# Small bias and sink loads issued from the sync queue with their preparation moved into the first FFN body, and the projection filler steps of the window mixer respaced

A Trainium2 kernel in raw Bass, reviewed for correctness before it was run.

## The reference

~~~python
import math
import jax, jax.numpy as jnp
from jax import lax
import numpy as np
D_MODEL = 1024
BATCH = 1
SEQ = 512
DEPTH = 2
CHUNK = 64
N_MIXERS = 3
N_FOX = len(range(0, DEPTH, N_MIXERS))
N_SWA = len(range(1, DEPTH, N_MIXERS))
N_RWKV = len(range(2, DEPTH, N_MIXERS))
HEAD_DIM = 64
FOX_HEADS = D_MODEL // HEAD_DIM
FOX_QBLOCK = 128
SWA_Q_HEADS = D_MODEL // HEAD_DIM
SWA_GROUP = 8
SWA_KV_HEADS = SWA_Q_HEADS // SWA_GROUP
SWA_WINDOW = 128
SWA_BAND = SWA_WINDOW // CHUNK
SWA_QKV = (SWA_Q_HEADS + 2 * SWA_KV_HEADS) * HEAD_DIM
RWKV_HEADS = D_MODEL // HEAD_DIM
RWKV_DECAY_LORA = 64
RWKV_A_LORA = 64
RWKV_GATE_LORA = 128
RWKV_GN_EPS = 64e-5
D_FF = 2816
RMS_EPS = 1e-6
kernel_name = "hybrid_fox_swa_rwkv7_macaron"
F32 = jnp.float32
def rms_norm(x, g):
    xf = x.astype(F32)
    y = xf * lax.rsqrt(jnp.mean(xf * xf, axis=-1, keepdims=True) + RMS_EPS)
    return (y * g.astype(F32)).astype(x.dtype)
def swiglu(x, w_in, w_out):
    gate, up = jnp.split(x @ w_in, 2, axis=-1)
    return (jax.nn.silu(gate) * up) @ w_out
def fox_mixer(x, w_in, b_f, w_o):
    B, T, D = x.shape
    H, Dh, QB = FOX_HEADS, HEAD_DIM, FOX_QBLOCK
    proj = x @ w_in
    q, k, v, f_logit = jnp.split(proj, [D, 2 * D, 3 * D], axis=-1)
    to_heads = lambda t: t.reshape(B, T, H, Dh).transpose(0, 2, 1, 3)
    q, k, v = to_heads(q), to_heads(k), to_heads(v)
    log_f = jax.nn.log_sigmoid((f_logit + b_f).astype(F32))
    c = jnp.cumsum(log_f, axis=1).transpose(0, 2, 1)
    nb = T // QB
    q_blocks = q.reshape(B, H, nb, QB, Dh).transpose(2, 0, 1, 3, 4)
    c_blocks = c.reshape(B, H, nb, QB).transpose(2, 0, 1, 3)
    q_pos = jnp.arange(T).reshape(nb, QB)
    k_pos = jnp.arange(T)
    scale = HEAD_DIM ** -0.5
    def block(args):
        qb, cb, pb = args
        s = jnp.einsum('bhqd,bhkd->bhqk', qb, k, preferred_element_type=F32) * scale
        s = s + cb[..., None] - c[:, :, None, :]
        s = jnp.where(pb[:, None] >= k_pos[None, :], s, -jnp.inf)
        p = jax.nn.softmax(s, axis=-1)
        return jnp.einsum('bhqk,bhkd->bhqd', p.astype(v.dtype), v)
    o = lax.map(block, (q_blocks, c_blocks, q_pos))
    o = o.transpose(1, 0, 3, 2, 4).reshape(B, T, D)
    return (o @ w_o).astype(x.dtype)
def swa_mixer(x, w_in, b_in, sinks, w_o):
    B, T, D = x.shape
    Hkv, G, Dh = SWA_KV_HEADS, SWA_GROUP, HEAD_DIM
    proj = x @ w_in + b_in
    q, k, v = jnp.split(proj, [SWA_Q_HEADS * Dh, (SWA_Q_HEADS + Hkv) * Dh], axis=-1)
    nc = T // CHUNK
    q = q.reshape(B, nc, CHUNK, Hkv, G, Dh)
    k = k.reshape(B, nc, CHUNK, Hkv, Dh)
    v = v.reshape(B, nc, CHUNK, Hkv, Dh)
    def band(t):
        padded = jnp.pad(t, ((0, 0), (SWA_BAND - 1, 0), (0, 0), (0, 0), (0, 0)))
        return jnp.concatenate([padded[:, j:j + nc] for j in range(SWA_BAND)], axis=2)
    kb, vb = band(k), band(v)
    key_chunk = (jnp.arange(nc)[:, None] + (jnp.arange(SWA_BAND * CHUNK) // CHUNK)[None, :]
                 - (SWA_BAND - 1))
    valid = (key_chunk >= 0)[None, :, None, None, None, :]
    s = jnp.einsum('bnqhgd,bnkhd->bnhgqk', q, kb, preferred_element_type=F32) * (Dh ** -0.5)
    s = jnp.where(valid, s, -jnp.inf)
    sink = sinks.astype(F32).reshape(Hkv, G)[None, None, :, :, None, None]
    m = jnp.maximum(jnp.max(s, axis=-1, keepdims=True), sink)
    p = jnp.exp(s - m)
    p = p / (jnp.sum(p, axis=-1, keepdims=True) + jnp.exp(sink - m))
    o = jnp.einsum('bnhgqk,bnkhd->bnqhgd', p.astype(vb.dtype), vb).reshape(B, T, D)
    return (o @ w_o).astype(x.dtype)
def rwkv7_mixer(x, mu, w_rkv, w0, w1, w2, a0, a1, a2, g1, g2, k_k, k_a, r_k, gn_w, gn_b, w_o):
    B, T, D = x.shape
    H, N = RWKV_HEADS, HEAD_DIM
    xx = jnp.pad(x, ((0, 0), (1, 0), (0, 0)))[:, :-1] - x
    mix = lambda i: x + xx * mu[i]
    xrkv = jnp.stack([mix(0), mix(1), mix(2)])
    r, k, v = jnp.einsum('pbtd,pde->pbte', xrkv, w_rkv)
    xw, xa, xg = mix(3), mix(4), mix(5)
    w_log = -jax.nn.softplus(-(w0 + jnp.tanh(xw @ w1) @ w2).astype(F32)) - 0.5
    decay = jnp.exp(-jnp.exp(w_log))
    a = jax.nn.sigmoid((a0 + (xa @ a1) @ a2).astype(F32))
    g = jax.nn.sigmoid(xg @ g1) @ g2
    r, k, v = r.astype(F32), k.astype(F32), v.astype(F32)
    kk = (k * k_k.astype(F32)).reshape(B, T, H, N)
    kk = kk / jnp.maximum(jnp.sqrt(jnp.sum(kk * kk, axis=-1, keepdims=True)), 1e-12)
    k = k * (1.0 + (a - 1.0) * k_a.astype(F32))
    heads = lambda t: t.reshape(B, T, H, N)
    rh, kh, vh, ah, wh = heads(r), heads(k), heads(v), heads(a), heads(decay)
    a_vec, b_vec = -kk, kk * ah
    to_time = lambda t: jnp.moveaxis(t, 1, 0)
    def step(S, inp):
        rt, wt, kt, vt, at, bt = inp
        sa = jnp.einsum('bhvk,bhk->bhv', S, at)
        S = S * wt[:, :, None, :] + sa[..., None] * bt[:, :, None, :] + vt[..., None] * kt[:, :, None, :]
        return S, jnp.einsum('bhvk,bhk->bhv', S, rt)
    S0 = jnp.zeros((B, H, N, N), F32)
    _, y = lax.scan(step, S0, tuple(to_time(t) for t in (rh, wh, kh, vh, a_vec, b_vec)))
    y = jnp.moveaxis(y, 0, 1)
    mean = jnp.mean(y, axis=-1, keepdims=True)
    var = jnp.mean(jnp.square(y - mean), axis=-1, keepdims=True)
    y = (y - mean) * lax.rsqrt(var + RWKV_GN_EPS)
    y = y * gn_w.astype(F32).reshape(H, N) + gn_b.astype(F32).reshape(H, N)
    y = y + jnp.sum(rh * kh * r_k.astype(F32), axis=-1, keepdims=True) * vh
    y = y.reshape(B, T, D).astype(x.dtype) * g
    return (y @ w_o).astype(x.dtype)
def setup_inputs(seed: int = 0) -> dict:
    key = jax.random.key(seed)
    ks = iter(jax.random.split(key, 32))
    nrm = lambda shape, s: jax.random.normal(next(ks), shape, F32) * s
    uni = lambda shape, lo, hi: jax.random.uniform(next(ks), shape, F32, lo, hi)
    D, H = D_MODEL, FOX_HEADS
    return {
        "x": nrm((BATCH, SEQ, D), 1.0),
        "norm_g": 1.0 + nrm((DEPTH, 3, D), 0.02),
        "ffn_w_in": nrm((DEPTH, 2, D, 2 * D_FF), D ** -0.5),
        "ffn_w_out": nrm((DEPTH, 2, D_FF, D), D_FF ** -0.5),
        "fox_w_in": nrm((N_FOX, D, 3 * D + H), D ** -0.5),
        "fox_b_f": uni((N_FOX, H), 1.0, 4.0),
        "fox_w_o": nrm((N_FOX, D, D), D ** -0.5),
        "swa_w_in": nrm((N_SWA, D, SWA_QKV), D ** -0.5),
        "swa_b_in": nrm((N_SWA, SWA_QKV), 0.02),
        "swa_sinks": nrm((N_SWA, SWA_Q_HEADS), 1.0),
        "swa_w_o": nrm((N_SWA, D, D), D ** -0.5),
        "rwkv_mu": uni((N_RWKV, 6, D), 0.0, 1.0),
        "rwkv_w_rkv": nrm((N_RWKV, 3, D, D), D ** -0.5),
        "rwkv_w0": uni((N_RWKV, D), -6.0, -1.0),
        "rwkv_w1": nrm((N_RWKV, D, RWKV_DECAY_LORA), 0.1 * D ** -0.5),
        "rwkv_w2": nrm((N_RWKV, RWKV_DECAY_LORA, D), 0.1 * RWKV_DECAY_LORA ** -0.5),
        "rwkv_a0": nrm((N_RWKV, D), 0.1),
        "rwkv_a1": nrm((N_RWKV, D, RWKV_A_LORA), D ** -0.5),
        "rwkv_a2": nrm((N_RWKV, RWKV_A_LORA, D), 0.5 * RWKV_A_LORA ** -0.5),
        "rwkv_g1": nrm((N_RWKV, D, RWKV_GATE_LORA), D ** -0.5),
        "rwkv_g2": nrm((N_RWKV, RWKV_GATE_LORA, D), RWKV_GATE_LORA ** -0.5),
        "rwkv_k_k": 0.85 + nrm((N_RWKV, D), 0.05),
        "rwkv_k_a": 1.0 + nrm((N_RWKV, D), 0.05),
        "rwkv_r_k": nrm((N_RWKV, RWKV_HEADS, HEAD_DIM), 0.1),
        "rwkv_gn_w": 1.0 + nrm((N_RWKV, D), 0.02),
        "rwkv_gn_b": nrm((N_RWKV, D), 0.02),
        "rwkv_w_o": nrm((N_RWKV, D, D), D ** -0.5),
        "final_g": 1.0 + nrm((D,), 0.02),
    }
def reference(x, norm_g, ffn_w_in, ffn_w_out, fox_w_in, fox_b_f, fox_w_o,
              swa_w_in, swa_b_in, swa_sinks, swa_w_o,
              rwkv_mu, rwkv_w_rkv, rwkv_w0, rwkv_w1, rwkv_w2, rwkv_a0, rwkv_a1, rwkv_a2,
              rwkv_g1, rwkv_g2, rwkv_k_k, rwkv_k_a, rwkv_r_k, rwkv_gn_w, rwkv_gn_b, rwkv_w_o,
              final_g):
    h = x
    for i in range(DEPTH):
        kind, j = i % N_MIXERS, i // N_MIXERS
        h = h + 0.5 * swiglu(rms_norm(h, norm_g[i, 0]), ffn_w_in[i, 0], ffn_w_out[i, 0])
        u = rms_norm(h, norm_g[i, 1])
        if kind == 0:
            m = fox_mixer(u, fox_w_in[j], fox_b_f[j], fox_w_o[j])
        elif kind == 1:
            m = swa_mixer(u, swa_w_in[j], swa_b_in[j], swa_sinks[j], swa_w_o[j])
        else:
            m = rwkv7_mixer(u, rwkv_mu[j], rwkv_w_rkv[j], rwkv_w0[j], rwkv_w1[j], rwkv_w2[j],
                            rwkv_a0[j], rwkv_a1[j], rwkv_a2[j], rwkv_g1[j], rwkv_g2[j],
                            rwkv_k_k[j], rwkv_k_a[j], rwkv_r_k[j], rwkv_gn_w[j], rwkv_gn_b[j],
                            rwkv_w_o[j])
        h = h + m
        h = h + 0.5 * swiglu(rms_norm(h, norm_g[i, 2]), ffn_w_in[i, 1], ffn_w_out[i, 1])
    return rms_norm(h, final_g)
_drawn_inputs = setup_inputs
def setup_inputs(seed=0):
    import zlib
    import numpy as np
    out = dict(_drawn_inputs(seed))
    spreads = {}
    factors = {'norm_g': 2.794, 'swa_b_in': 3.353, 'swa_sinks': 8.0, 'final_g': 3.119}
    for name, (base, spread) in spreads.items():
        noise = np.random.default_rng([zlib.crc32(name.encode()), seed]).standard_normal(out[name].shape)
        drawn = base * np.exp(spread * noise) if base else spread * noise
        out[name] = __import__('jax').numpy.asarray(drawn.astype(out[name].dtype))
    for name, factor in factors.items():
        out[name] = (out[name] * factor).astype(out[name].dtype)
    return out
~~~

## The kernel before

This version passed the check below.

Parts that the change does not touch are left out, as marked.

~~~python
from contextlib import ExitStack
import numpy as np
import concourse.bass as bass
from concourse import mybir
F32 = mybir.dt.float32
F32R = mybir.dt.float32r
BF16 = mybir.dt.bfloat16
ALU = mybir.AluOpType
ACT = mybir.ActivationFunctionType
AX_X = mybir.AxisListType.X
P = 128
SEQ = 512
D = 1024
DFF = 2816
HEADS = 16
DH = 64
KV_HEADS = 2
TB = SEQ // P
KB = D // P
FB = DFF // P
PAIRS = HEADS // 2
RMS_EPS = 1e-6
QSCALE = DH ** -0.5
MASKED = -1e30
RAW = 4
SPLIT = 2
UNIT = 1024
LOOK = SPLIT
IN_BODIES = FB // 2
IN_UNITS = 4
OUT_KBS = [range(3 * u, 3 * u + 3) for u in range(6)] + [range(18, 20), range(20, 22)]
OUT_COLS = 3 * 256
OUT_BODIES = 2
WO_KBS = [range(0, 4), range(4, 8)]
FFN_UNITS = IN_BODIES * IN_UNITS + (KB // 2) * len(OUT_KBS)
WO_UNITS = (KB // 2) * len(WO_KBS)
V_UNITS = 8
FOX_UNITS = 1 + V_UNITS + 2 * PAIRS + WO_UNITS
SWA_UNITS = 2 + PAIRS + WO_UNITS
FFN_BASE = [0, FFN_UNITS + FOX_UNITS, 2 * FFN_UNITS + FOX_UNITS, 3 * FFN_UNITS + FOX_UNITS + SWA_UNITS]
MIX_BASE = [FFN_UNITS, 3 * FFN_UNITS + FOX_UNITS]
TOTAL_UNITS = 4 * FFN_UNITS + FOX_UNITS + SWA_UNITS
FOX_BASE, SWA_BASE = MIX_BASE
FOX_KEYS = [(i + 1) * P for i in range(TB)]
FOX_BANK = [2, 2, 3, 4]
FOX_BANK_AT = [0, P, 0, 0]
FOX_P_AT = [sum(FOX_KEYS[:i]) for i in range(TB)]
CHUNK = 64
CHUNKS = SEQ // CHUNK
HALF = CHUNKS // 2
GROUP_PAIRS = PAIRS // KV_HEADS
ORDER = (3, 2, 0, 1)
def build(nc, x, gains, ffn_in, ffn_out, mix_w, fox_b, swa_bq, swa_bk, swa_bv, sinks, y):
    ctx = ExitStack()
    with ctx:
        def sb(name, shape, dt=F32):
            return ctx.enter_context(nc.sbuf_tensor(name, shape, dt))
        def sem(name):
            return ctx.enter_context(nc.semaphore(name))
# ... lines 60 to 64 left out
        V_AT, O_AT, PT_AT, K_AT, Q_AT = 0, 4096, 8192, 9216, 10240
        FOX_Q_AT = [[9216, 9216], [9728, 10240]]
        FOX_K_AT = [10752, 11264]
# ... lines 68 to 84 left out
        rstd = sb("rstd", [P, TB])
        bf = sb("bf", [HEADS, 1])
        bq = sb("bq", [P, PAIRS])
        bq_scaled = sb("bq_scaled", [P, PAIRS])
        bk = sb("bk", [P, 1])
        bv = sb("bv", [P, 1])
        sink = sb("sink", [P, PAIRS])
        nsink = sb("nsink", [P, PAIRS])
        nmax = sb("nmax", [P, 2, TB])
        psum_p = sb("psum_p", [P, 2, TB])
# ... lines 95 to 105 left out
        bank = [ctx.enter_context(nc.psum_tensor(f"bank{b}", [P, 512], F32)) for b in range(8)]
        x_loaded = [sem(f"x_loaded{t}") for t in range(TB)]
        gain_loaded = sem("gain_loaded")
        small_loaded = sem("small_loaded")
        raw_loaded = [sem(f"raw_loaded{s}") for s in range(RAW)]
        w_hi_ready = sem("w_hi_ready")
# ... lines 112 to 147 left out
        nmax_ready = sem("nmax_ready")
        biases_ready = sem("biases_ready")
        expd = sem("expd")
        rsum_ready = sem("rsum_ready")
# ... lines 152 to 186 left out
        y_turned = sem("y_turned")
        y_scaled_dve = sem("y_scaled_dve")
        y_scaled_act = sem("y_scaled_act")
        y_stored = sem("y_stored")
        def window_q(part, half, par, j):
            a = Q_AT + (j % 2) * CHUNKS * P
            return part[64 * half:64 * half + 64, a:a + CHUNKS * P]\
                .rearrange("p (n par q) -> p n par q", par=2, q=CHUNK)[:, :, par, :]
        def pair_output(b, par):
            return b[0:DH, :].rearrange("p (n par q) -> p n par q", par=2, q=CHUNK)[:, :, par, :]
        def beside(par):
            return slice(64 - 64 * par, 128 - 64 * par)
        def chunks(ap):
            return ap.rearrange("p (n c) -> p n c", c=CHUNK)
        def x_piece(g):
            piece = scratch[:, g * D:(g + 1) * D] if g < 3 else x_last[:, :]
            return piece.rearrange("p (t c) -> p t c", c=256)
        VS_AT = V_AT + SEQ
        block = ctx.enter_context(nc.Block())
        def blk(t, m, n=1):
            return t[:, m * SEQ:(m + n) * SEQ]
        def f32(ap):
            return ap.bitcast(F32)
        def dyn(t, start, size=SEQ):
            return t[:, bass.ds(start, size)]
        @block.sync
        def _(sp):
            def load_x(g):
                sp.dma_start(x_piece(g), x.rearrange("(t p) d -> p t d", p=P)[:, :, 2 * g * P:2 * (g + 1) * P])\
                  .then_inc(x_loaded[g], 16)
            def load(slot, src, cols, wait=None):
                if wait is not None:
                    sp.wait_ge(w_ready, wait)
                sp.dma_start(raw[:, slot, 0:cols], src).then_inc(raw_loaded[slot], 16)
            def load_ffn(f):
                base = FFN_BASE[f]
                def load_in(i):
                    for r in range(IN_UNITS):
                        first = f == 0 and type(i) is int
                        load((base + r) % RAW, ffn_in[f, i, r], UNIT,
                             None if first else base + 4 * i + r - RAW + 1)
                        if first:
                            for g in {0: (0,), 1: (1, 2, 3)}.get(r, ()):
                                load_x(g)
                load_in(0)
                with sp.Fori(1, IN_BODIES) as i:
                    load_in(i)
                out = base + IN_BODIES * IN_UNITS
                with sp.Fori(0, (KB // 2) * len(OUT_KBS) // RAW) as i:
                    for r in range(RAW):
                        load((out + r) % RAW, ffn_out[f, i, r], OUT_COLS, out + 4 * i + r - RAW + 1)
            def load_mixer(base, first, units):
                for n in range(units):
                    load((base + n) % RAW, mix_w[first + n], UNIT, base + n - RAW + 1)
            load_ffn(0)
            load_mixer(FOX_BASE, 0, FOX_UNITS)
            load_ffn(1)
            load_ffn(2)
            load_mixer(SWA_BASE, FOX_UNITS, SWA_UNITS)
            load_ffn(3)
            for n in range(2 * TB):
                t, half_d = n % TB, n // TB
                sp.wait_ge((y_scaled_dve, y_scaled_act)[n % 2], n // 2 + 1)
                sp.dma_start(y[t * P:(t + 1) * P, half_d * 512:(half_d + 1) * 512],
                             raw[:, n // 2, (n % 2) * 512:(n % 2 + 1) * 512]).then_inc(y_stored, 16)
            sp.wait_ge(y_stored, 16 * 2 * TB)
        @block.gpsimd
        def _(pool):
            def in_turn(k, ins, s):
                ins.then_inc(s, 1)
                pool.wait_ge(s, k)
            in_turn(1, pool.memset(ident[:, :], 0.0), consts_pool)
            in_turn(2, pool.affine_select(out=ident[:, :], in_=ident[:, :], compare_op=ALU.not_equal, fill=1.0,
                                          base=0, pattern=[[-1, P]], channel_multiplier=1), consts_pool)
            in_turn(1, pool.memset(ones[:, :], 1.0), ident_ready)
# ... lines 262 to 278 left out
            def fox_picks():
                pool.wait_ge(unit_used, FOX_BASE)
                for t in range(HEADS):
                    par, j = t % 2, t // 2
                    if par == 0 and j >= 1:
                        pool.wait_ge(scored, TB * (t - 1))
                    if par == 1 and j >= 2:
                        pool.wait_ge(scored, TB * (t - 3))
                    rows, at = beside(par), FOX_Q_AT[par][j % 2]
                    in_turn(t + 1, pool.tensor_copy(wide_lo[rows, at:at + SEQ],
                                                    pick[rows, t:t + 1].to_broadcast([64, SEQ])), picked)
            def zero_window_half():
                pool.wait_ge(unit_used, SWA_BASE)
# ... lines 292 to 302 left out
        def _(pe):
            def products(out, pairs, first, last):
                n = 3 * len(pairs)
                k = 0
                for (a_hi, a_lo), (b_hi, b_lo) in pairs:
                    for a, b in ((a_hi, b_hi), (a_hi, b_lo), (a_lo, b_hi)):
                        mm = pe.matmul(out, a, b, start=first and k == 0, stop=last and k == n - 1)
                        k += 1
                return mm
# ... lines 312 to 341 left out
            def ffn(f, nn):
                base = FFN_BASE[f]
                def in_body(i):
                    peeled = type(i) is int
                    for r in range(IN_UNITS):
                        slot = (base + r) % SPLIT
                        pe.wait_ge(w_ready, base + 4 * i + r + 1)
                        if not peeled and r == 0:
                            pe.wait_ge(gate_scaled, FB * f + 2 * i)
                        if not peeled and r == 2:
                            pe.wait_ge(up_scaled, FB * f + 2 * i)
                        for q in range(4):
                            kb = 4 * (r % 2) + q
                            if peeled and r < 2:
                                if f == 0 and kb in (2, 4):
                                    turn_x(kb + 2)
                                    turn_x(kb + 3)
                                pe.wait_ge(u_ready, 8 * nn + kb + 1)
                            for c in range(2):
                                a = q * 256 + c * P
                                mm = products(bank[2 * (r // 2) + c][:, :], [(w(slot, a, a + P), u(kb))],
                                              kb == 0, kb == KB - 1)
                            if f == 0 and peeled and r == 2 and q == 2:
                                token_sums(nn, 5)
                        mm.then_inc(unit_used, 1)
# ... lines 367 to 373 left out
                pe.wait_ge(a_ready, FB * (f + 1) - 4)
                out_stage(base + IN_BODIES * IN_UNITS, nn + 1, OUT_KBS, 0, final_wait=FB * (f + 1))
            def out_pair(n, m, ready, per_pair):
                for k, kbs in enumerate(WO_KBS):
# ... lines 378 to 404 left out
            def mixer_out_stage(n, nn, fill, ready, per_pair):
# ... lines 406 to 408 left out
                for m in range(2, KB // 2):
                    for _ in out_pair(n, m, ready, per_pair):
                        pass
            def out_stage(base, nn, kbs, at, final_wait=None):
                units = 2 * len(kbs)
                def body(i):
                    for r in range(units):
# ... lines 416 to 418 left out
                        if k == 0:
                            pe.wait_ge(h_ready, 8 * nn + 4 * i + 2 * mp - 2)
                        if final_wait is not None:
                            if r == len(kbs) - 2:
                                pe.wait_ge(a_ready, final_wait)
# ... lines 424 to 443 left out
            def fox(nn):
# ... lines 445 to 492 left out
                def value(t, kb):
                    at = TB * t + kb
                    pe.wait_ge(pt_ready, at + 1)
                    if kb == 0 and t:
                        pe.wait_ge(o_ready, t)
                    v_at = V_AT + kb * D + t * DH
# ... lines 499 to 503 left out
                def fillers(n):
                    for m in range(2 * PAIRS):
                        yield from project(n + m, m % 2, (qk_scaled, m - 1) if m >= 2 else None)
                    yield from first_out_pairs(n + 2 * PAIRS, [0] * 7 + [1], (qk_scaled, 2 * PAIRS), o_ready, 2, (expd, TB * HEADS))
                fill = fillers(n)
                n += 2 * PAIRS + len(WO_KBS)
                AHEAD = 3
# ... lines 511 to 513 left out
                for t in range(HEADS + 1):
# ... lines 515 to 527 left out
                    allowed = {HEADS - 3: range(KB - AHEAD), HEADS - 2: (0, 3, 6), HEADS - 1: (0, 3, 6),
                               HEADS: (0, 4)}.get(t, range(KB))
                    fillers = 0
                    for s in steps:
                        if s == "f":
                            if fillers in allowed:
                                next(fill, None)
                            fillers += 1
                        elif s[0] == "s":
# ... lines 537 to 551 left out
            def window(nn):
                n = SWA_BASE
                k_steps, v_steps = project(n, 1, None), project(n + 1, 2, None)
                n += 2
                for steps, first, last in ((k_steps, 0, 6), (v_steps, 0, 6), (k_steps, 6, 8), (v_steps, 6, 8)):
                    for kb in range(first, last):
                        pe.wait_ge(u_ready, 8 * nn + kb + 1)
                        if kb < KB - 1:
# ... lines 560 to 564 left out
                def score(j, half):
                    if j:
                        pe.wait_ge(w_expd, CHUNKS * (j - 1) + HALF * (half + 1))
                    for n in range(HALF * half, HALF * (half + 1)):
# ... lines 569 to 571 left out
                        for k, part in enumerate((wide_hi, wide_lo)):
                            mm = pe.matmul(out, part[:, q_at:q_at + P], wide_hi[:, k_at:k_at + P],
                                           start=k == 0, stop=k == 1 and n > 0)
                        if n == 0:
                            mm = pe.matmul(out[:, CHUNK:P], ident_bf[:, :], all_masked[:, :],
# ... lines 577 to 585 left out
                    mm.then_inc(w_turned, 1)
                def value(j, half):
                    pe.wait_ge(w_pt_ready, 2 * j + half + 1)
                    if j == 0:
                        pe.wait_ge(v_moved, 1)
                    if j:
                        pe.wait_ge(w_o_ready, 2 * (j - 1) + half + 1)
                    for n in range(HALF * half, HALF * (half + 1)):
                        v_at = V_AT + n // 2 * P if n % 2 or n == 0 else VS_AT + (n // 2 - 1) * P
                        v_at += j // GROUP_PAIRS * DH
                        p_at = PT_AT + half * SEQ + (n % HALF) * P
                        mm = products(bank[6 + half][0:DH, (n % HALF) * P:(n % HALF + 1) * P],
                                      [(wide(v_at, v_at + DH), wide(p_at, p_at + P))], True, True)
                    mm.then_inc(w_pv_done, 1)
                def fillers(n):
                    for j in range(PAIRS):
                        free_at = (w_q_scaled, j - 1) if j > 1 else (w_k_scaled, 1) if j else None
                        yield from project(n + j, j % 2, free_at)
                    yield from first_out_pairs(n + PAIRS, [0] * 6 + [1, 0], (w_q_scaled, PAIRS), w_o_ready, 2,
                                               (w_expd, CHUNKS * PAIRS))
                fill = fillers(n)
                n += PAIRS + len(WO_KBS)
                def f(steps):
                    for _ in range(steps):
                        next(fill, None)
                f(5)
                row_sums(nn)
                f(KB + 2)
                for j in range(PAIRS + 1):
                    before, after_0, after_1, between, end = {PAIRS - 2: (1, 0, 1, 1, 1), PAIRS - 1: (1, 1, 0, 1, 0),
                                                              PAIRS: (0, 0, 1, 1, 0)}.get(j, (1, 1, 2, 2, 2))
                    f(before)
                    if j < PAIRS:
                        if j == 0:
                            pe.wait_ge(zeroed, 1)
                        if j % GROUP_PAIRS == 0:
                            pe.wait_ge(w_k_ready, j // GROUP_PAIRS + 1)
                        pe.wait_ge(w_q_copied, j + 1)
                        pe.wait_ge(w_q_ready, j + 1)
                        score(j, 0)
                    if j == 0:
                        pe.wait_ge(w_v_biased, 1)
                        for t in range(TB):
                            mm = pe.transpose(bank[7][:, t * P:(t + 1) * P], sq[:, 0, t * P:(t + 1) * P], ident[:, :])
                        mm.then_inc(w_v_turned, 1)
                    f(after_0)
                    if j:
                        turn(j - 1, 0)
                    if j < PAIRS:
                        score(j, 1)
                    f(after_1)
                    if j:
                        turn(j - 1, 1)
                        value(j - 1, 0)
                    f(between)
                    if j:
                        value(j - 1, 1)
                    f(end)
                mixer_out_stage(n - len(WO_KBS), nn + 1, fill, w_o_ready, 2)
            ffn(0, 0)
            fox(1)
# ... lines 647 to 650 left out
            for half_d in range(2):
                for t in range(TB):
                    if half_d == 1 and t == TB - 1:
                        pe.wait_ge(ms_ready, 7)
                    for k in range(4):
                        m = 4 * half_d + k
                        if t == 0:
                            pe.wait_ge(u_hi_ready, 8 * 6 + m + 1)
                        if t == 0 and half_d == 1 and k == 3:
                            token_sums(6, 7)
                        mm = pe.transpose(bank[4 * half_d + t][:, k * P:(k + 1) * P],
# ... lines 662 to 664 left out
        def _(act):
# ... lines 666 to 671 left out
            def split_next(used, base, r, turn_of, cols=UNIT):
                act.wait_ge(unit_used, used)
                q = r + LOOK
                split_hi(q, base, cols, 16 * (turn_of + (base + q) // RAW + 1))
            def scaled_block(nn, i4, r):
                m_at = (i4 + r) * SEQ
                if nn == 6:
                    act.wait_ge(sq_ready, 8 * nn + i4 + r + 1)
                act.wait_ge(h_ready, 8 * nn + i4 + r + 1)
                act.activation(dyn(u_hi if nn < 6 else h, m_at), dyn(h, m_at), ACT.Copy,
                               scale=gain[:, bass.ds(8 * nn + i4 + r, 1)]).then_inc(u_hi_ready, 1)
            def square(i4, r):
                act.activation(sq[:, r % 2, :], dyn(h, (i4 + r) * SEQ), ACT.Square).then_inc(sq_ready, 1)
            def post_pair(nn, i4, r):
                for c in range(2):
                    act.wait_ge(acc_ready, 9 * nn + i4 + r + c)
                    if nn < 6:
                        scaled_block(nn, i4, r + c)
                    else:
                        act.wait_ge(h_ready, 8 * nn + i4 + r + c + 1)
                    square(i4, r + c)
                if nn == 6:
                    for c in range(2):
                        scaled_block(nn, i4, r + c)
            split_hi(0, 0, UNIT, 16)
            act.wait_ge(gain_loaded, 16)
            for m in range(KB):
                scaled_block(0, 0, m)
                if m == 3:
                    split_hi(1, 0, UNIT, 16)
            act.dma_start(bf[:, :], fox_b).then_inc(small_loaded, 16)
            act.dma_start(bq[:, :], swa_bq).then_inc(small_loaded, 16)
            act.dma_start(bk[:, :], swa_bk).then_inc(small_loaded, 16)
            act.dma_start(bv[:, :], swa_bv).then_inc(small_loaded, 16)
            for par in range(2):
                act.dma_start(sink[64 * par:64 * par + 64, :], sinks[par:par + 1, :].to_broadcast([64, PAIRS]))\
                   .then_inc(small_loaded, 16)
            def row_copy(nn):
                act.wait_ge(row_sum, nn + 1)
                act.activation(rstd_row[:, :], bank[5][:, :], ACT.Copy).then_inc(row_ready, 1)
            def ffn(f, nn, last):
                base = FFN_BASE[f]
                def in_body(i):
                    for r in range(IN_UNITS):
                        split_next(base + 4 * i + r + 1, base, r, i)
                        if f == 0 and type(i) is int and r == 0:
                            for m in range(KB):
                                act.wait_ge(acc_ready, m)
                                square(0, m)
                        if type(i) is int and r == 2:
                            row_copy(nn)
                        if r == 2:
                            for c in range(2):
                                act.wait_ge(gate_scaled, FB * f + 2 * i + c + 1)
                                act.activation(silu_buf[:, c * SEQ:(c + 1) * SEQ],
                                               g_scaled_buf[:, c * SEQ:(c + 1) * SEQ], ACT.Silu)\
                                   .then_inc(silu_ready, 1)
                        if r == 3:
                            for c in range(2):
                                act.wait_ge(prod_ready, FB * f + 2 * i + c + 1)
                                act.activation(dyn(wide_hi, 2 * SEQ * i + c * SEQ),
                                               up_buf[:, c * SEQ:(c + 1) * SEQ], ACT.Copy)\
                                   .then_inc(a_hi_ready, 1)
                in_body(0)
                with act.Fori(1, IN_BODIES) as i:
                    in_body(i)
                out_stage(base + IN_BODIES * IN_UNITS, nn + 1, OUT_KBS, OUT_COLS, last)
            def out_stage(base, nn, kbs, cols, last=False, first_split=False):
                units = 2 * len(kbs)
                def body(i):
                    for r in range(units):
                        if first_split and i == 0 and r == 0:
                            continue
                        if not (last and type(i) is int and i == OUT_BODIES - 1 and r + LOOK >= units):
                            split_next(base + units * i + r + 1, base, r, units // RAW * i,
                                       cols if r + LOOK < units else UNIT)
# ... lines 748 to 885 left out
            def window(nn):
                n = SWA_BASE
                for _ in range(2):
                    step(n)
                    n += 1
                act.wait_ge(biases_ready, 1)
                row_copy(nn)
                window_k_hi(0)
# ... lines 894 to 897 left out
                for j in range(PAIRS + 1):
                    b = j % 2
                    def exps(half):
                        act.wait_ge(w_nmax_ready, 2 * j + half + 1)
                        if half == 0 and j >= 2:
                            act.wait_ge(w_turned, 2 * (j - 1))
                            act.wait_ge(w_rsum_ready, j - 1)
# ... lines 905 to 935 left out
                    if j < PAIRS:
                        exps(1)
                        act.activation(esink[:, b, :], wmax[:, b, :], ACT.Exp, bias=sink[:, j:j + 1])\
                           .then_inc(w_esink_ready, 1)
                    if j + 1 < PAIRS:
# ... lines 941 to 965 left out
        def _(dve):
# ... lines 967 to 971 left out
            def residual(nn, i4, r, src, scale):
                m_at = (i4 + r) * SEQ
                dve.scalar_tensor_tensor(out=dyn(h, m_at), in0=src, scalar=scale, in1=dyn(h, m_at),
                                         op0=ALU.mult, op1=ALU.add).then_inc(h_ready, 1)
            def scaled_lo(nn, i4, r):
                m_at = (i4 + r) * SEQ
                dve.wait_ge(u_hi_ready, 8 * nn + i4 + r + 1)
                dve.scalar_tensor_tensor(out=dyn(u_lo, m_at), in0=dyn(h, m_at),
                                         scalar=gain[:, bass.ds(8 * nn + i4 + r, 1)],
                                         in1=f32(dyn(u_hi, m_at)), op0=ALU.mult, op1=ALU.subtract)\
                   .then_inc(u_ready, 1)
            def add_squares(nn, i4, r):
                dve.wait_ge(sq_ready, 8 * nn + i4 + r + 1)
                dve.wait_ge(acc_ready, 9 * nn + i4 + r + 1)
                dve.tensor_tensor(acc[:, :], acc[:, :], sq[:, r % 2, :], ALU.add).then_inc(acc_ready, 1)
            def mean_squares(nn, b):
                dve.wait_ge(tok_sum, nn + 1)
                dve.tensor_scalar(ms[:, :], bank[b][:, 0:2 * TB].rearrange("p (t two) -> p t two", two=2)[:, :, 0],
                                  1.0 / D, RMS_EPS, ALU.mult, ALU.add).then_inc(ms_ready, 1)
                if nn < 6:
                    dve.memset(acc[:, :], 0.0).then_inc(acc_ready, 1)
            def diagonals(nn):
                dve.wait_ge(rstd_ready, nn + 1)
                for t in range(TB):
                    last = dve.tensor_scalar(diag[:, t * P:(t + 1) * P], ident[:, :], rstd[:, t:t + 1], None,
                                             ALU.mult)
                last.then_inc(diag_ready, 1)
            dve.memset(acc[:, :], 0.0).then_inc(acc_ready, 1)
            split_lo(0, 1)
            for g in range(KB // 2):
                for m in (2 * g, 2 * g + 1):
                    dve.wait_ge(x_turned, m + 1)
                    dve.tensor_copy(h[:, m * SEQ:(m + 1) * SEQ], bank[4 + m % 4][:, :]).then_inc(h_ready, 1)
                if g == 0:
                    dve.wait_ge(gain_loaded, 16)
                for m in (2 * g, 2 * g + 1):
                    scaled_lo(0, 0, m)
                if g == 1:
                    split_lo(1, 2)
            dve.wait_ge(small_loaded, 16 * 6)
            dve.tensor_scalar(nsink[:, :], sink[:, :], -1.0, None, ALU.mult)
            dve.tensor_scalar(bq_scaled[:, :], bq[:, :], QSCALE, None, ALU.mult).then_inc(biases_ready, 1)
            dve.wait_ge(consts, 1)
            def ffn(f, nn, last):
                base = FFN_BASE[f]
                def in_body(i):
                    first = type(i) is int
                    for r in range(IN_UNITS):
                        split_lo(base + r + LOOK, base + 4 * i + r + LOOK + 1)
                        if f == 0 and first and r == 0:
                            for m in range(KB):
                                add_squares(0, 0, m)
                        if first and r == 1:
                            mean_squares(nn, 5)
                            diagonals(nn)
                        if r == (2 if first else 1):
                            dve.wait_ge(unit_used, base + 4 * i + 2)
                            if first:
                                dve.wait_ge(row_ready, nn + 1)
                            for c in range(2):
                                dve.tensor_tensor(g_scaled_buf[:, c * SEQ:(c + 1) * SEQ], bank[c][:, :],
                                                  rstd_row[:, :], ALU.mult).then_inc(gate_scaled, 1)
                        if r == 3:
                            dve.wait_ge(unit_used, base + 4 * i + 4)
                            for c in range(2):
                                dve.tensor_tensor(up_buf[:, c * SEQ:(c + 1) * SEQ], bank[2 + c][:, :],
                                                  rstd_row[:, :], ALU.mult).then_inc(up_scaled, 1)
                            for c in range(2):
                                up = up_buf[:, c * SEQ:(c + 1) * SEQ]
                                dve.wait_ge(silu_ready, FB * f + 2 * i + c + 1)
                                dve.wait_ge(up_scaled, FB * f + 2 * i + c + 1)
                                dve.tensor_tensor(up, up, silu_buf[:, c * SEQ:(c + 1) * SEQ], ALU.mult)\
                                   .then_inc(prod_ready, 1)
                            for c in range(2):
                                dve.wait_ge(a_hi_ready, FB * f + 2 * i + c + 1)
                                dve.tensor_tensor(dyn(wide_lo, 2 * SEQ * i + c * SEQ),
                                                  up_buf[:, c * SEQ:(c + 1) * SEQ],
                                                  f32(dyn(wide_hi, 2 * SEQ * i + c * SEQ)), ALU.subtract)\
                                   .then_inc(a_ready, 1)
                in_body(0)
                with dve.Fori(1, IN_BODIES) as i:
                    in_body(i)
                out_stage(base + IN_BODIES * IN_UNITS, nn + 1, OUT_KBS, 0.5, OUT_COLS, last)
            def out_stage(base, nn, kbs, scale, cols, last=False, first_split=False):
                units = 2 * len(kbs)
                def body(i):
                    for r in range(units):
                        if first_split and i == 0 and r == 0:
                            continue
                        if not (last and type(i) is int and i == OUT_BODIES - 1 and r + LOOK >= units):
                            split_lo(base + r + LOOK, base + units * i + r + LOOK + 1,
                                     cols if r + LOOK < units else UNIT)
# ... lines 1064 to 1081 left out
            def fox(nn):
# ... lines 1083 to 1091 left out
                dve.wait_ge(unit_used, FOX_BASE + 2)
                dve.tensor_tensor(x0, bank[4][0:HEADS, :], rstd_row[0:HEADS, :], ALU.mult).then_inc(f_chain, 1)
                dve.wait_ge(f_chain, 1)
                dve.tensor_scalar(x0, x0, bf[:, 0:1], None, ALU.add).then_inc(f_chain, 1)
                dve.wait_ge(f_chain, 2)
                dve.scalar_tensor_tensor(out=x1, in0=x0, scalar=-1.0, in1=x0, op0=ALU.mult, op1=ALU.max)\
                   .then_inc(f_chain, 1)
                dve.tensor_scalar(x3, x0, 0.0, None, ALU.min).then_inc(f_chain, 1)
                for k in range(1, V_UNITS):
                    step(n)
                    if k == 1:
# ... lines 1103 to 1107 left out
                        dve.wait_ge(f_chain, 6)
                        dve.tensor_tensor_scan(x0, x3, x2, 0.0, ALU.mult, ALU.add).then_inc(f_chain, 1)
                    if k == 2:
                        dve.wait_ge(f_act, 3)
# ... lines 1112 to 1114 left out
                    if k % 4 == 3:
                        for t in range(TB):
                            dve.wait_ge(v_hi_ready, TB * (k // 4) + t + 1)
                            a = V_AT + t * D + (k // 4) * 512
                            dve.scalar_tensor_tensor(out=wide_lo[:, a:a + 512], in0=bank[4 * (k // 4) + t][:, :],
                                                     scalar=rstd[:, t:t + 1], in1=f32(wide_hi[:, a:a + 512]),
                                                     op0=ALU.mult, op1=ALU.subtract).then_inc(v_ready, 1)
                def project_scaled(n, is_q, count):
                    if count:
# ... lines 1124 to 1126 left out
                    if is_q:
                        dve.scalar_tensor_tensor(out=scaled, in0=bank[0][:, :], scalar=QSCALE, in1=rstd_row[:, :],
                                                 op0=ALU.mult, op1=ALU.mult).then_inc(qk_scaled, 1)
                    else:
                        dve.tensor_tensor(scaled, bank[1][:, :], rstd_row[:, :], ALU.mult).then_inc(qk_scaled, 1)
                def project_lo(count, j, is_q):
                    dve.wait_ge(qk_hi_ready, count)
# ... lines 1134 to 1220 left out
            def window(nn):
# ... lines 1222 to 1226 left out
                diagonals(nn)
                dve.wait_ge(biases_ready, 1)
                dve.wait_ge(row_ready, nn + 1)
                def project_scaled(n, j):
# ... lines 1231 to 1234 left out
                    dve.scalar_tensor_tensor(out=scaled, in0=bank[j % 2][:, :], scalar=QSCALE, in1=rstd_row[:, :],
                                             op0=ALU.mult, op1=ALU.mult).then_inc(w_q_scaled, 1)
                dve.tensor_tensor(sq[:, 1, :], bank[1][:, :], rstd_row[:, :], ALU.mult).then_inc(w_k_scaled, 1)
                project_scaled(n, 0)
                dve.tensor_tensor(sq[:, 0, :], bank[2][:, :], rstd_row[:, :], ALU.mult).then_inc(w_v_scaled, 1)
                window_k_lo(0)
                window_q_lo(0)
                dve.wait_ge(w_v_scaled, 1)
                dve.tensor_scalar(sq[:, 0, :], sq[:, 0, :], bv[:, 0:1], None, ALU.add).then_inc(w_v_biased, 1)
                step(n)
                n += 1
                for j in range(PAIRS + 1):
                    b = j % 2
                    def row_max(half):
# ... lines 1249 to 1254 left out
                        dve.wait_ge(w_maxed, 2 * j + half + 1)
                        dve.tensor_scalar(part, part, nsink[:, j:j + 1], None, ALU.min).then_inc(w_nmax_ready, 1)
                    def pt_lo(half):
                        a = PT_AT + half * SEQ
# ... lines 1259 to 1286 left out
                    if j < PAIRS:
# ... lines 1288 to 1295 left out
                        dve.tensor_tensor(part, part, wrsum[:, b, :].unsqueeze(2).to_broadcast([P, CHUNKS, P]),
                                          ALU.mult).then_inc(w_p_ready, 1)
                        step(n)
                        n += 1
# ... lines 1300 to 1354 left out
def kernel(**inputs):
# ... lines 1356 to 1359 left out
    args = {k: nc.dram_tensor(k + "_dram", v.shape, mybir.dt.from_np(v.dtype), kind="ExternalInput").ap()
            for k, v in arrays.items()}
    y = nc.dram_tensor("y_dram", (SEQ, D), F32, kind="ExternalOutput").ap()
# ... lines 1363 to 1366 left out
~~~

## The change

The six small parameter loads (`bf`, `bq`, `bk`, `bv` and the two halves of `sink`) leave the scalar engine's start-up path and are issued by the sync engine, behind the first four weight units and the x pieces. The vector engine no longer waits for them before its first FFN body. It waits and computes `nsink` and `bq_scaled` at unit 3 of that body. In the window mixer one projection step per pair moves from before the probability transposes to after the second half of the scores, so the transposes start sooner while the steps per pair stay the same.

~~~diff
--- before.py
+++ after.py
@@ -213,8 +213,16 @@
         def _(sp):
             def load_x(g):
                 sp.dma_start(x_piece(g), x.rearrange("(t p) d -> p t d", p=P)[:, :, 2 * g * P:2 * (g + 1) * P])\
                   .then_inc(x_loaded[g], 16)
+            def load_small():
+                sp.dma_start(bf[:, :], fox_b).then_inc(small_loaded, 16)
+                sp.dma_start(bq[:, :], swa_bq).then_inc(small_loaded, 16)
+                sp.dma_start(bk[:, :], swa_bk).then_inc(small_loaded, 16)
+                sp.dma_start(bv[:, :], swa_bv).then_inc(small_loaded, 16)
+                for par in range(2):
+                    sp.dma_start(sink[64 * par:64 * par + 64, :], sinks[par:par + 1, :].to_broadcast([64, PAIRS]))\
+                      .then_inc(small_loaded, 16)
             def load(slot, src, cols, wait=None):
                 if wait is not None:
                     sp.wait_ge(w_ready, wait)
                 sp.dma_start(raw[:, slot, 0:cols], src).then_inc(raw_loaded[slot], 16)
@@ -227,8 +235,10 @@
                              None if first else base + 4 * i + r - RAW + 1)
                         if first:
                             for g in {0: (0,), 1: (1, 2, 3)}.get(r, ()):
                                 load_x(g)
+                            if r == IN_UNITS - 1:
+                                load_small()
                 load_in(0)
                 with sp.Fori(1, IN_BODIES) as i:
                     load_in(i)
                 out = base + IN_BODIES * IN_UNITS
@@ -612,9 +622,9 @@
                 row_sums(nn)
                 f(KB + 2)
                 for j in range(PAIRS + 1):
                     before, after_0, after_1, between, end = {PAIRS - 2: (1, 0, 1, 1, 1), PAIRS - 1: (1, 1, 0, 1, 0),
-                                                              PAIRS: (0, 0, 1, 1, 0)}.get(j, (1, 1, 2, 2, 2))
+                                                              PAIRS: (0, 0, 1, 1, 0)}.get(j, (1, 0, 3, 2, 2))
                     f(before)
                     if j < PAIRS:
                         if j == 0:
                             pe.wait_ge(zeroed, 1)
@@ -698,15 +708,8 @@
             for m in range(KB):
                 scaled_block(0, 0, m)
                 if m == 3:
                     split_hi(1, 0, UNIT, 16)
-            act.dma_start(bf[:, :], fox_b).then_inc(small_loaded, 16)
-            act.dma_start(bq[:, :], swa_bq).then_inc(small_loaded, 16)
-            act.dma_start(bk[:, :], swa_bk).then_inc(small_loaded, 16)
-            act.dma_start(bv[:, :], swa_bv).then_inc(small_loaded, 16)
-            for par in range(2):
-                act.dma_start(sink[64 * par:64 * par + 64, :], sinks[par:par + 1, :].to_broadcast([64, PAIRS]))\
-                   .then_inc(small_loaded, 16)
             def row_copy(nn):
                 act.wait_ge(row_sum, nn + 1)
                 act.activation(rstd_row[:, :], bank[5][:, :], ACT.Copy).then_inc(row_ready, 1)
             def ffn(f, nn, last):
@@ -1007,11 +1010,8 @@
                 for m in (2 * g, 2 * g + 1):
                     scaled_lo(0, 0, m)
                 if g == 1:
                     split_lo(1, 2)
-            dve.wait_ge(small_loaded, 16 * 6)
-            dve.tensor_scalar(nsink[:, :], sink[:, :], -1.0, None, ALU.mult)
-            dve.tensor_scalar(bq_scaled[:, :], bq[:, :], QSCALE, None, ALU.mult).then_inc(biases_ready, 1)
             dve.wait_ge(consts, 1)
             def ffn(f, nn, last):
                 base = FFN_BASE[f]
                 def in_body(i):
@@ -1020,8 +1020,13 @@
                         split_lo(base + r + LOOK, base + 4 * i + r + LOOK + 1)
                         if f == 0 and first and r == 0:
                             for m in range(KB):
                                 add_squares(0, 0, m)
+                        if f == 0 and first and r == 3:
+                            dve.wait_ge(small_loaded, 16 * 6)
+                            dve.tensor_scalar(nsink[:, :], sink[:, :], -1.0, None, ALU.mult)
+                            dve.tensor_scalar(bq_scaled[:, :], bq[:, :], QSCALE, None, ALU.mult)\
+                               .then_inc(biases_ready, 1)
                         if first and r == 1:
                             mean_squares(nn, 5)
                             diagonals(nn)
                         if r == (2 if first else 1):
~~~

## The check

The check is the build for the chip, then a run in the instruction-level simulator with its race detector on. The run must end, and the outputs must be finite and agree with the reference within bounds. The ways it can end:

A. it passes
B. a data race: two accesses to the same memory (SBUF, PSUM or DRAM) that nothing orders, a PSUM bank conflict among them
C. a semaphore race: a wait that different increments can meet, or an increment or clear that is not ordered with a wait and can change what the wait sees
D. deadlock or hang: instructions wait on each other for ever, whether the build finds the cycle, the simulator stops, or the run times out
E. NaN or inf turns up in an output or on the way
F. wrong values: finite, but they differ from the reference by more than the check allows
G. a read of memory that was never written or still holds another tile's data, or an access out of bounds
H. the build refuses the kernel: no space, an operand or instruction that the hardware rules do not allow, or a check of the builder such as low-precision accumulation
I. the chip stops the program with an error

## The review, before the run

**Small loads: count and blocking.** `load_small()` runs only under `first`, that is `f == 0 and type(i) is int`, and at `r == IN_UNITS - 1`, so it runs once. It issues 4 + 2 DMAs of 16, or 96, and the only wait shown is `dve.wait_ge(small_loaded, 16 * 6)`. The full total leaves no partial count that a different set of increments could meet.

Before it, sync issues four raw loads with `wait=None` and four x loads. Nothing blocks on the way, so the DMAs always start. The trips of `sp.Fori(1, IN_BODIES)`, which do wait on `w_ready`, come afterwards. The vector wait at r=3 therefore cannot close a cycle through sync.

The Trainium skill's page "DMA: Bandwidth & Descriptors" puts SP and ACT both on hardware descriptor generation. The transfers are plain copies without a cast, and the broadcast is on the source, so changing the issuer breaks no rule.

**Readers of the small tensors.**
- `bf` is read by the vector engine in `fox`, after that engine has passed the r=3 block of FFN 0.
- `bv`, `nsink` and `bq_scaled` belong to `window`, much later on the vector engine and behind `dve.wait_ge(biases_ready, 1)`.
- `sink` is a scalar-engine bias operand. That engine executes `act.wait_ge(biases_ready, 1)` at the start of `window`. The increment sits on `bq_scaled`, which follows the wait for all 96, so DMA completion is ordered for the scalar engine too.
- Issuing the DMAs from the scalar engine never gave completion order, so nothing is lost there.

`biases_ready` is still incremented once: the block is guarded by `f == 0 and first and r == 3`, and the `Fori` bodies have a non-int `i`. No wait on it appears in the scalar engine's FFN 0 code.

**Window filler steps: the place deserving the least trust.** The default goes from (1, 1, 2, 2, 2) to (1, 0, 3, 2, 2), both 8 steps. Before the loop, 5 + (8 + 2) = 15 steps are taken. At 8 steps per projection, `f(before)` at pair j finishes projection j+1, and the moved step is the first of projection j+2. That step carries no final `unit_used` increment, so no engine waits for it. Only its own waits move later.

Those waits might have ordered something for `turn(j-1, 0)` or `score(j, 1)`:
- The first is `w_q_scaled` ≥ j+1. It is already implied by `pe.wait_ge(w_q_ready, j + 1)` before `score(j, 0)`.
- The second is `w_ready` for the unit of projection j+2. For j ≥ 1 this appears to follow vector trip j-1's `w_p_ready`, and the transposes need those probabilities anyway.
- The old table already had `after_0` = 0 at `PAIRS - 2`, where `turn(5, 0)` and `score(6, 1)` ran without a filler between, and it passed. The steady-state guards therefore stand alone.
- At j=0 there is no turn. `pe.wait_ge(w_v_biased, 1)` before the V transposes follows the vector reads of banks 0, 1 and 2. The scalar read of bank 5 is covered by `row_ready`.

Projection j+2 writes `bank[j % 2]`, and its own `free_at` still precedes its first matmul. Value outputs use banks 6 and 7, and the score and transpose accesses keep their relative order.

**Deadlock.** `turn(j-1, 0)` needs the probabilities of pair j-1. `score(j, 1)` needs `w_expd` ≥ 8(j-1)+8 = 8j. Both derive from scores and projections that PE has already issued. After each trip the filler total is unchanged, so `first_out_pairs` still begins after step 64, in pair 6 whose tuple is untouched.

**Numerics and memory.** Operands and each bank's accumulation order are the same. No tile is resized or aliased. Every small tensor is filled before its first read.

The remaining doubt is the hidden bodies of `project`, `turn` and `score`. The existing zero-filler case largely settles it.

Chances: A 95%, B 2%, C 0.5%, D 1%, E 0.2%, F 0.5%, G 0.4%, H 0.3%, I 0.1%.
Forecast: A

## The result

The version passed the check.

## Which parts matter

Each of these was run through the same check:

- the change without its part at lines 702 to 708 (from `act.dma_start(bf[:, :], fox_b).then_inc(small_loaded, 16)`) of the kernel before: failed with a data race ("RaceCondition: Single-core race (core 0) / WRITE(bf) without proper synchronization with prior op WRITE(bf) that updates small_loaded to 16, but this WRITE only waited on small_loaded >= 0. Both are SDMA packets (numbered per (queue, engine) ring, over the whole run, in the order their producers registered them): prior is packets on HWDGE queue of SP (qSPDynamicHW) engines 0,1,2,3,4,5,6,7,8,9,10,11,12,13,14,15 (#8 on engine 0); current is packets on HWDGE queue of Activation (qActDynamicHW) engines 0,1,2,3,4,5,6,7,8,9,10,11,12,13,14,15 (#1 on engine 0): ")
- the change without its part at lines 1011 to 1013 (from `dve.wait_ge(small_loaded, 16 * 6)`) of the kernel before: passed the check

## Why

**One set of loads.** `load_small()` issues six DMAs of 16, so `small_loaded` ends at 96, and the vector engine waits with `dve.wait_ge(small_loaded, 16 * 6)`. A full total leaves no doubt about which DMA has landed. The removal from the scalar engine is the other half of the move. The run that kept the scalar loads failed with a data race: the second write of `bf` "only waited on small_loaded >= 0" after the sync engine's write of the same tensor. With both sets issued, 96 could also be met by a mixture of 192. Waiting for fewer than 96 would be unsafe too, because completion is not in issue order (not run).

**The loads are always reached.** In `load_ffn(0)` the first four unit loads take `wait=None`, and `load_x` has no wait. `load_small()` follows at `r == IN_UNITS - 1`, before `sp.Fori(1, IN_BODIES)`. The run that kept the early vector block decides this. There the vector engine waited for 96 before any FFN body, and the run still passed.

Placed after the `Fori`, the loads would likely hang (not run):
- Unit n waits for `w_ready` of n - 3.
- The vector engine, stopped at r=3 of its first body, has called `split_lo` for units 0 to 5. If each call raises `w_ready` by one (its body is left out), the count stands at 6.
- Sync then stops at unit 10, trip 2, r=2, which asks for 7. The small loads stand behind that wait in the sync stream.
- The vector call for unit 6 stands behind the wait for 96. Each engine would wait for the other.

**The readers.** `nsink` and `bq_scaled` are computed after the wait for 96, and the second carries `biases_ready`. In `window` both `act.wait_ge(biases_ready, 1)` and `dve.wait_ge(biases_ready, 1)` precede the later work. `bf` is read in `fox`, later in the vector stream than the wait. Keeping the early block raises `biases_ready` to 2 and writes both tensors twice, and that run passed. Dropping the early block is therefore not what keeps the result right; it only moves the wait.

**The fillers.** The default tuple was (1, 1, 2, 2, 2) and is (1, 0, 3, 2, 2), eight steps either way, used for j = 0 to 5. If a projection is eight steps, as the `k_steps` ranges suggest, 15 steps come before the loop. After `f(before)` at trip j, for j = 0 to 6, the total is 16 + 8j, which ends projection j+1. The moved step is the first of projection j+2. It goes to a bank guarded by `free_at`, `(w_q_scaled, j - 1)` in the generator's own index, and no wait in the lines shown depends on its old place.

A slip to seven steps would reach only 15 + 42 + 4 + 1 = 62 at trip 7. `pe.wait_ge(w_q_copied, j + 1)` would then stand before the last two steps of projection 7 in the same stream (not run).

**Not settled.** Neither part run has the respacing alone or leaves it out, so only the passes of the whole version and of the run that kept the early vector block speak for it. The bodies of `project`, `turn` and `score` are left out wholly or in part. No time is shown, so neither part's gain is known.

## On a chip

Nothing shown ran on a chip. By the Trainium skill's page "PSUM — Partial Sum Buffer", two engines on one bank and quadrant at once raise an error and can spoil data, so the respaced matmuls depend on the same semaphores holding under real timing. Whether either move saves time rests on nothing shown.

## The review in hindsight

The forecast was right. The deciding step was "Nothing blocks on the way, so the DMAs always start", read from `wait=None` and from the place of `load_small()` before the `Fori`; the run with the early vector wait kept bears it out. The tuple sums and the 15 steps before the loop also hold.

Three small gaps are real. The review places `bq_scaled` with the vector engine's readers, though no visible line reads it. It also lists no reader for `bk`. Both engines wait on `biases_ready` in `window`, so the ordering stands for a read by either that follows its wait, but the claim went further than the code shown. The review also says that `turn(5, 0)` and `score(6, 1)` ran without a filler between, but no table puts one there: `f(after_0)` stands between `score(j, 0)` and `turn(j - 1, 0)`. The zero-filler case at `PAIRS - 2` was a sound precedent for those two calls standing next to each other, not a proof for the hidden bodies.

## What to carry to other kernels

When loads move from one issuing engine to another, check that the old set is gone: the run that kept both sets failed with a write against a write on `bf`. Then follow the new issuer's stream up to the loads and list every wait on it, because a consumer may wait early only if none of those needs a step that the consumer takes after its own wait. When filler work is respaced, compare the running total at each wait that needs it, not only the sum per trip.
